# A change to a kernel

A Trainium2 kernel in raw Bass. Each change is traced through the code before it is run; then its result is given, and at the end why.

## The inputs

From the reference program:

~~~python
D_MODEL = 2048
BATCH = 1
SEQ = 256
DEPTH = 2
HEAD_DIM = 128
D_ATT = D_MODEL // 2
N_HEADS_ATT = D_ATT // HEAD_DIM
Q_BLOCK = 128
D_SC = D_MODEL // 4
N_GROUPS_SC = 4
SC_WIDTH = 3
D_CF = D_MODEL // 4
N_GROUPS_CF = 4
CF_WIDTH = 31
N_BRANCH = 3
D_FF = 4 * D_MODEL
N_IN = 3 * D_ATT + 3 * D_SC + 2 * D_CF + N_BRANCH * D_MODEL
RMS_EPS = 1e-6
LN_EPS = 1e-5
kernel_name = 'gated_parallel_hybrid_sb_conv_block'
_drawn_inputs = setup_inputs
def setup_inputs(seed: int = 0) -> dict:
    key = jax.random.key(seed)
    ks = jax.random.split(key, 20)
    f32 = jnp.float32
    def nrm(k, shape, fan_in):
        return jax.random.normal(k, shape, f32) * (fan_in ** -0.5)
    def gain(k, shape):
        return jnp.ones(shape, f32) + 0.02 * jax.random.normal(k, shape, f32)
    return {
        'x': jax.random.normal(ks[0], (BATCH, SEQ, D_MODEL), f32),
        'ln_mix_pre': gain(ks[1], (DEPTH, D_MODEL)),
        'ln_mix_post': gain(ks[2], (DEPTH, D_MODEL)),
        'ln_mlp_pre': gain(ks[3], (DEPTH, D_MODEL)),
        'ln_mlp_post': gain(ks[4], (DEPTH, D_MODEL)),
        'w_in': nrm(ks[5], (DEPTH, D_MODEL, N_IN), D_MODEL),
        'conv_a_w': nrm(ks[6], (DEPTH, SC_WIDTH, D_SC), SC_WIDTH),
        'proj_a': nrm(ks[7], (DEPTH, D_SC, D_MODEL), D_SC),
        'proj_b': nrm(ks[8], (DEPTH, D_ATT, D_MODEL), D_ATT),
        'conv_c_w': nrm(ks[9], (DEPTH, CF_WIDTH, D_CF), CF_WIDTH),
        'conv_c_b': 0.02 * jax.random.normal(ks[10], (DEPTH, D_CF), f32),
        'norm_c_g': gain(ks[11], (DEPTH, D_CF)),
        'norm_c_b': 0.02 * jax.random.normal(ks[12], (DEPTH, D_CF), f32),
        'proj_c': nrm(ks[13], (DEPTH, D_CF, D_MODEL), D_CF),
        'w_o': nrm(ks[14], (DEPTH, D_MODEL, D_MODEL), D_MODEL),
        'w_up': nrm(ks[15], (DEPTH, D_MODEL, D_FF), D_MODEL),
        'w_down': nrm(ks[16], (DEPTH, D_FF, D_MODEL), D_FF),
    }
def setup_inputs(seed=0):
    import zlib
    import numpy as np
    out = dict(_drawn_inputs(seed))
    spreads = {}
    factors = {'ln_mix_post': 2.741,
     'ln_mlp_pre': 3.016,
     'ln_mlp_post': 9.884,
     'norm_c_g': 5.07,
     'norm_c_b': 5.972}
    for name, (base, spread) in spreads.items():
        noise = np.random.default_rng([zlib.crc32(name.encode()), seed]).standard_normal(out[name].shape)
        drawn = base * np.exp(spread * noise) if base else spread * noise
        out[name] = __import__('jax').numpy.asarray(drawn.astype(out[name].dtype))
    for name, factor in factors.items():
        out[name] = (out[name] * factor).astype(out[name].dtype)
    return out
~~~

## The kernel

This version passes the check below. Parts that the changes do not touch are left out, as marked.

~~~python
from contextlib import ExitStack
import numpy as np
import concourse.bass as bass
import concourse.mybir as mybir
F32 = mybir.dt.float32
F32R = mybir.dt.float32r
ALU = mybir.AluOpType
ACT = mybir.ActivationFunctionType
P = 128
T = 256
D = 2048
DEPTH = 2
HEADS, HD = 8, 128
D_ATT, D_SC, D_CF, D_FF = D // 2, D // 4, D // 4, 4 * D
TAPS_A, TAPS_C = 3, 31
RMS_EPS, LN_EPS = 1e-6, 1e-5
SCALE = HD ** -0.5
NT = D // P
GT = 4
NG = NT // GT
GW = GT * T
KK = 4
CW = KK * GT * P
PAIRS = HEADS // 2
ZW = T + P
BIG = 3e38
G_MIX_PRE, G_MIX_POST, G_MLP_PRE = 0, NT, 2 * NT
W_A = 3 * NT
W_C = W_A + GT * TAPS_A
B_C = W_C + GT * TAPS_C
G_LN = B_C + GT
B_LN = G_LN + GT
G_MLP_POST = B_LN + GT
NPAR = G_MLP_POST + NT
C_RMS, C_LN, C_NU, C_NO, C_MASK, C_BOUND = 0, P, 2 * P, 3 * P, 4 * P, 5 * P
NCONST = 5 * P + ZW
R_HEAD = 11
R_MIX = 4 * NG
R_OUT = NG
R_MLP = 2 * NG * NG
ROUNDS = R_HEAD + R_MIX + R_OUT + R_MLP
CHUNKS = 4 * ROUNDS
HALVES = 2 * CHUNKS
HALF = CW // 2
AHEAD = 3
USES = (32, 31)
TAP_PLAN = {1: (0, 0, 2), 2: (2, 2, 1), 3: (2, 2, 1), 4: (2, 2, 1), 5: (2, 2, 1), 6: (2, 2, 1), 7: (0, 2, 2)}
def build(nc, w_stream, x_in, params_in, consts_in, y_out):
    ctx = ExitStack()
    with ctx:
        def sem(name):
            return ctx.enter_context(nc.semaphore(name))
        KB = 1024
        slab = ctx.enter_context(nc.sbuf_tensor("slab", [P, 207 * KB // 4], F32))
# ... lines 55 to 61 left out
        def at(name, shape, dt, offset):
            return nc.alloc_sbuf_tensor_at(name, shape, dt, offset=base + offset)
        raw = at("raw", [P, 4, CW], F32, region(32 * KB))
# ... lines 65 to 67 left out
        h_hi = at("h_hi", [P, NT, T], F32R, region(16 * KB))
        h_lo = at("h_lo", [P, NT, T], F32R, region(16 * KB))
# ... lines 70 to 86 left out
        ln_work = at("ln_work", [P, GW], F32, r + 4 * KB)
        g = region(20 * KB)
        slot = at("slot", [P, 5, GW], F32, g)
        PAD_C, PAD_A = TAPS_C - 1, TAPS_A - 1
# ... lines 91 to 94 left out
        TV = T + 2
        var = at("var", [P, TV], F32, region(4 * TV))
        rstd = at("rstd", [P, TV], F32, region(4 * TV))
        newton = at("newton", [P, TV], F32, region(4 * TV))
        consts = at("consts", [P, NCONST], F32, region(4 * NCONST))
        par_all = at("par_all", [P, (DEPTH + 1) * NPAR], F32, region(4 * (DEPTH + 1) * NPAR))
        par = at("par", [P, NPAR], F32, region(4 * NPAR))
        ps = ctx.enter_context(nc.psum_tensor("ps", [P, 8, 512], F32))
        def buf(b):
            return ps[:, 2 * b:2 * b + 2, :].rearrange("p b c -> p (b c)")
        scores = ps[:, 4:6, 0:ZW]
        att_out = ps[:, 6, :]
        stat = ps[:, 7, 0:TV]
        def tiles(ap):
            return ap.rearrange("p (i t) -> p i t", t=T)
        def over_tiles(ap):
            return ap.unsqueeze(1).to_broadcast([P, GT, T])
        raw_landed = [sem(f"raw_landed{c}") for c in range(4)]
        x_landed = [sem(f"x_landed{n}") for n in range(NG)]
        consts_landed = sem("consts_landed")
        params_landed = sem("params_landed")
# ... lines 116 to 118 left out
        buf_free = [sem("buf0_free"), sem("buf1_free")]
        par_ready = sem("par_ready")
        squares_ready = sem("squares_ready")
        sum_ready = sem("sum_ready")
        stat_full = sem("stat_full")
        var_ready = sem("var_ready")
        rstd_guess = sem("rstd_guess")
        h_hi_ready = sem("h_hi_ready")
        h_ready = sem("h_ready")
        x_ready = sem("x_ready")
        glu_scaled = sem("glu_scaled")
        gate_sig = sem("gate_sig")
        qk_ready = sem("qk_ready")
        v_ready = sem("v_ready")
# ... lines 133 to 160 left out
        y_gained = sem("y_gained")
# ... lines 162 to 166 left out
        def _(sp):
            def load_x(n):
                group = (slice(None), slice(n * GT, (n + 1) * GT), slice(None))
                sp.dma_start(x[group], x_in[group]).then_inc(x_landed[n], 16)
            def load_first(c):
                sp.dma_start(raw[:, c, :], w_stream[c]).then_inc(raw_landed[c], 16)
            load_first(0)
            load_x(0)
            load_first(1)
            load_x(1)
            sp.dma_start(consts[:], consts_in).then_inc(consts_landed, 16)
            for c in (2, 3):
                load_x(c)
                load_first(c)
            with sp.Fori(1, DEPTH * ROUNDS) as rnd:
                for c in range(4):
                    sp.wait_ge(lo_ready, 8 * rnd + 2 * (c - 3))
                    sp.dma_start(raw[:, c, :], w_stream[4 * rnd + c]).then_inc(raw_landed[c], 16)
            for c in range(2):
                sp.wait_ge(lo_ready, DEPTH * HALVES + 2 * (c - 3))
                sp.dma_start(raw[:, c, :], w_stream[c]).then_inc(raw_landed[c], 16)
            for c in range(NG):
                sp.wait_ge(x_ready, 2 * DEPTH * NG + c + 1)
                group = (slice(None), slice(c * GT, (c + 1) * GT), slice(None))
                sp.dma_start(y_out[group], x[group]).then_inc(stored, 16)
            sp.wait_ge(stored, 16 * NG)
        @block.gpsimd
        def _(pool):
            pool.sem_inc(sum_ready, 1)
            def sum_groups(first, groups=NG):
                for n in range(1, groups):
                    pool.wait_ge(squares_ready, first + (n + 1))
                    s = pool.tensor_tensor(slot[:, 0, :], slot[:, 0, :], slot[:, n, :], ALU.add)
                    if n < groups - 1:
                        pool.drain()
                s.then_inc(sum_ready, 1)
            with pool.Fori(0, DEPTH) as l:
                sum_groups(l * 28)
                sum_groups(l * 28 + 4, NG - 1)
                sum_groups(l * 28 + 8)
                with pool.Fori(0, NG) as quarter:
                    sum_groups(l * 28 + quarter * 4 + 12, NG - 1)
        @block.scalar
        def _(act):
            def split(l, rnd, m):
                if m % 2 == 0:
                    act.wait_ge(raw_landed[m // 2], 16 * (l * ROUNDS + rnd + 1))
                act.wait_ge(half_used, l * HALVES + rnd * 8 + (m + 1))
                act.activation(w_hi[:, m % 4, :], raw[:, m // 2, m % 2 * HALF:(m % 2 + 1) * HALF],
                               ACT.Copy).then_inc(hi_ready, 1)
            def round_(l, rnd, tail, hooks={}):
                for m in range(8):
                    if m in hooks:
                        hooks[m]()
                    ahead = m + AHEAD
                    split(l, rnd + ahead // 8, ahead % 8)
                tail()
            def full(l, rnd):
                act.wait_ge(half_used, l * HALVES + rnd * 8 + (8 + 4))
            def squares(source, n, sums):
                if n == 0:
                    act.wait_ge(sum_ready, sums + 1)
                act.activation(slot[:, n, :], source, ACT.Square).then_inc(squares_ready, 1)
            def group(a, n):
                return a[:, n * GT:(n + 1) * GT, :].rearrange("p i t -> p (i t)")
            def guess_rstd(count, r=rstd[:], w=TV):
                act.wait_ge(var_ready, count)
                act.activation(r, var[:, 0:w], ACT.Ln)
                act.drain()
                act.activation(r, r, ACT.Exp, scale=-0.5).then_inc(rstd_guess, 1)
            def gained(n, gain, ready):
                act.wait_ge(x_landed[n], 16)
                act.wait_ge(x_ready, ready + (n + 1))
                for i in range(GT):
                    t = n * GT + i
                    s = act.activation(h_hi[:, t, :], x[:, t, :], ACT.Copy, scale=par[:, gain + t:gain + t + 1])
                s.then_inc(h_hi_ready, 1)
            def ln_and_exp():
                act.preload_act_table_set("natural_log_exp_and_others")
            act.dma_start(par_all[:], params_in).then_inc(params_landed, 16)
            ln_and_exp()
            split(0, 0, 0)
            split(0, 0, 1)
            act.wait_ge(par_ready, 1)
            gained(0, G_MIX_PRE, 0)
            split(0, 0, 2)
            with act.Fori(0, DEPTH) as l:
                def groups(members, gain, sums, ready):
                    for n in members:
                        gained(n, gain, ready)
                    for n in ((0, 1) if 1 in members else members):
                        squares(group(x, n), n, sums)
                def glu_gate():
                    act.wait_ge(glu_scaled, l + 1)
                    act.activation(factor[:], factor[:], ACT.Sigmoid).then_inc(gate_sig, 1)
                def nothing():
                    return None
                args = (G_MIX_PRE, 7 * l, 2 * NG * l)
                round_(l, 0, nothing, {0: lambda: groups((1,), *args), 1: lambda: groups((2,), *args),
                                       3: lambda: groups((3,), *args)})
                round_(l, 1, nothing, {3: lambda: guess_rstd(5 * l + 1), 5: glu_gate})
                with act.Fori(2, 6) as rnd:
                    round_(l, rnd, nothing)
                def scores_to_log(p):
                    act.wait_ge(scores_full, PAIRS * l + (p + 1))
                    act.activation(att[:], scores, ACT.Abs)
                    act.drain()
                    act.activation(att[:], att[:], ACT.Exp, scale=-1.0)
                    act.drain()
                    act.activation(att[:], att[:], ACT.Ln, bias=1.0).then_inc(softplus_log, 1)
                def exponentials(p):
                    act.wait_ge(log_a_ready, PAIRS * l + (p + 1))
                    act.activation(att[:], att[:], ACT.Exp).then_inc(att_ready, 1)
                def heads_out(p):
                    act.wait_ge(out_full, PAIRS * l + (p + 1))
                    act.activation(yb_hi[:, 2 * p:2 * p + 2, :].rearrange("p i t -> p (i t)"), att_out,
                                   ACT.Copy).then_inc(yb_hi_ready, 1)
# ... lines 284 to 300 left out
                round_(l, 8, sc_c_tail, {3: lambda: scores_to_log(1), 5: lambda: exponentials(1)})
                def sc_u_late():
                    exponentials(2)
                    guess_rstd(5 * l + 2, ln_work[:, 0:T], T)
                round_(l, 9, lambda: heads_out(2), {3: lambda: scores_to_log(2), 5: sc_u_late})
                def ln_sigmoid():
                    act.wait_ge(ln_ready, l + 1)
                    act.activation(ln_work[:], conv_c[:].rearrange("p i t -> p (i t)"),
                                   ACT.Sigmoid).then_inc(ln_sig, 1)
                def sc_b_tail():
                    heads_out(3)
                    act.wait_ge(silu_ready, l + 1)
                    act.activation(group(yc_hi, 0), conv_c[:].rearrange("p i t -> p (i t)"),
                                   ACT.Copy).then_inc(yc_hi_ready, 1)
                    act.wait_ge(ya_float, l + 1)
                    act.activation(group(ya_hi, 0), conv_a[:].rearrange("p i t -> p (i t)"),
# ... lines 317 to 345 left out
                def mlp_quarter(quarter, start=None):
                    first = quarter * (2 * NG) + (R_HEAD + R_MIX + R_OUT)
                    def squared(n):
                        act.wait_ge(f_float, l * 16 + quarter * 4 + (n + 1))
                        act.activation(group(mid_hi, n), slot[:, 4, :], ACT.Square).then_inc(f_hi_ready, 1)
                    if start:
                        round_(l, first, nothing, start)
                        round_(l, first + 1, lambda: squared(1),
                               {3: lambda: guess_rstd(5 * l + 4), 5: lambda: squared(0)})
                    for n in range(2 if start else 0, NG):
                        round_(l, first + n, lambda: squared(n))
                    for n in range(NG):
                        def down():
                            act.wait_ge(y_added, l * 16 + quarter * 4 + (n + 1))
                            squares(group(y, n), n, 7 * l + quarter + 3)
                        round_(l, first + NG + n, down)
                mlp_args = (G_MLP_PRE, 7 * l + 2, 2 * NG * l + NG)
                mlp_quarter(0, {0: lambda: groups((0, 1), *mlp_args), 1: lambda: groups((2,), *mlp_args),
                                3: lambda: groups((3,), *mlp_args)})
                with act.Fori(1, NG) as quarter:
                    mlp_quarter(quarter)
                def y_times_gain(n):
                    for i in range(GT):
                        t = n * GT + i
                        s = act.activation(y[:, t, :], y[:, t, :], ACT.Copy,
                                           scale=par[:, G_MLP_POST + t:G_MLP_POST + t + 1])
                    s.then_inc(y_gained, 1)
                act.drain()
                y_times_gain(0)
                guess_rstd(5 * l + 5, rstd[:, 0:T], T)
                for n in range(1, NG):
                    y_times_gain(n)
                act.wait_ge(par_ready, l + 2)
                gained(0, G_MIX_PRE, 2 * NG * (l + 1))
        @block.vector
        def _(dve):
            def split(l, rnd, m):
                dve.wait_ge(hi_ready, l * HALVES + rnd * 8 + (m + 1))
                dve.tensor_tensor(w_lo[:, m % 4, :], raw[:, m // 2, m % 2 * HALF:(m % 2 + 1) * HALF],
                                  w_hi[:, m % 4, :].bitcast(F32), ALU.subtract).then_inc(lo_ready, 1)
            def round_(l, rnd, tail, hooks={}):
                for m in range(8):
                    if m in hooks:
                        hooks[m]()
                    ahead = m + AHEAD
                    split(l, rnd + ahead // 8, ahead % 8)
                tail()
            def nothing():
                return None
            def full(l, rnd, c=3):
                dve.wait_ge(half_used, l * HALVES + rnd * 8 + (2 * (c + 1) + 4))
            def group(a, n):
                return a[:, n * GT:(n + 1) * GT, :].rearrange("p i t -> p (i t)")
            def flat(a):
                return a[:].rearrange("p i t -> p (i t)")
            def lo(out, exact, hi):
                return dve.tensor_tensor(out, exact, hi.bitcast(F32), ALU.subtract)
            def variance(count, eps, w=TV):
                dve.wait_ge(stat_full, count)
                dve.tensor_scalar(var[:, 0:w], stat[:, 0:w], eps, None, ALU.add).then_inc(var_ready, 1)
            def refine(count, r=rstd[:], w=TV):
                dve.wait_ge(rstd_guess, count)
                dve.scalar_tensor_tensor(newton[:, 0:w], r, -0.5, r, ALU.mult, ALU.mult)
                dve.drain()
                dve.tensor_tensor(newton[:, 0:w], newton[:, 0:w], var[:, 0:w], ALU.mult)
                dve.drain()
                dve.scalar_tensor_tensor(r, newton[:, 0:w], 1.5, r, ALU.add, ALU.mult)
                dve.drain()
            def scaled(out, b, scale=1.0):
                return dve.scalar_tensor_tensor(tiles(out), tiles(buf(b)), scale, over_tiles(rstd[:, 0:T]),
                                                ALU.mult, ALU.mult)
            def gained_lo(n, gain, done):
                dve.wait_ge(h_hi_ready, done + (n + 1))
                for i in range(GT):
                    t = n * GT + i
                    s = dve.scalar_tensor_tensor(h_lo[:, t, :], x[:, t, :], par[:, gain + t:gain + t + 1],
                                                 h_hi[:, t, :].bitcast(F32), ALU.mult, ALU.subtract)
                s.then_inc(h_ready, 1)
            def residual(n):
                dve.tensor_tensor(tiles(slot[:, 4, :]), y[:, n * GT:(n + 1) * GT, :], over_tiles(rstd[:, 0:T]),
                                  ALU.mult)
                dve.drain()
                dve.tensor_tensor(group(x, n), group(x, n), slot[:, 4, :], ALU.add).then_inc(x_ready, 1)
                dve.drain()
            dve.wait_ge(params_landed, 16)
            dve.tensor_copy(par[:], par_all[:, 0:NPAR])
            dve.drain().then_inc(par_ready, 1)
            dve.sem_inc(x_ready, NG)
            split(0, 0, 0)
            split(0, 0, 1)
            gained_lo(0, G_MIX_PRE, 0)
            split(0, 0, 2)
            with dve.Fori(0, DEPTH) as l:
                dve.tensor_copy(par[:, G_MLP_POST:NPAR], par_all[:, bass.ds(l * NPAR + G_MLP_POST, NT)])
                taps_done = [0]
                def taps(count):
                    for tap in range(taps_done[0], taps_done[0] + count):
                        for i in range(GT):
# ... lines 444 to 458 left out
                def glu_gate():
                    refine(5 * l + 1)
                    full(l, 0)
                    scaled(factor[:], 0).then_inc(buf_free[0], 1)
                    dve.drain().then_inc(glu_scaled, 1)
# ... lines 464 to 469 left out
                def glu():
                    full(l, 1)
                    dve.tensor_tensor(glu_pad[:, :, PAD_C:PAD_C + T], tiles(buf(1)), tiles(factor[:]),
                                      ALU.mult).then_inc(buf_free[1], 1)
                    dve.drain()
                    taps(TAP_PLAN[1][2])
                round_(l, 0, nothing, {0: lambda: gained_lo(1, G_MIX_PRE, 8 * l), 1: lambda: gained_lo(2, G_MIX_PRE, 8 * l),
                                       3: lambda: gained_lo(3, G_MIX_PRE, 8 * l)})
                round_(l, 1, glu, {3: first_variance, 4: glu_gate, 6: gate_times_rstd})
                for i, (dst, half) in enumerate(((q, 0), (k, 0), (q, 1), (k, 1))):
                    early, late, last = TAP_PLAN[2 + i]
                    def take():
                        full(l, 2 + i)
                        scaled(group(dst, half), i % 2, SCALE if dst is q else 1.0).then_inc(buf_free[i % 2], 1)
                        taps(last)
                        dve.drain().then_inc(qk_ready, 1)
# ... lines 486 to 488 left out
                def softplus(p):
                    dve.wait_ge(softplus_log, PAIRS * l + (p + 1))
                    for e in range(2):
                        dve.scalar_tensor_tensor(soft[:, e, :], scores[:, e, :], 0.0, att[:, e, :], ALU.max, ALU.add)
                    dve.drain()
                    dve.wait_ge(consts_landed, 16)
                    for e in range(2):
                        for at_ in (0, T):
                            s = dve.tensor_tensor(soft[:, e, at_:at_ + P], soft[:, e, at_:at_ + P],
                                                  consts[:, C_MASK:C_MASK + P], ALU.mult)
                    s.then_inc(softplus_ready, 1)
# ... lines 500 to 503 left out
                def heads_lo(p):
                    dve.wait_ge(yb_hi_ready, PAIRS * l + (p + 1))
                    pair = (slice(None), slice(2 * p, 2 * p + 2), slice(None))
                    lo(yb_lo[pair].rearrange("p i t -> p (i t)"), att_out,
                       yb_hi[pair].rearrange("p i t -> p (i t)")).then_inc(yb_ready, 1)
# ... lines 509 to 516 left out
                def sc_c_late():
                    bounded(1)
                    dve.wait_ge(mean_full, l + 1)
                    dve.tensor_tensor(conv_c[:], conv_c[:], over_tiles(stat[:, 0:T]),
                                      ALU.subtract).then_inc(centred, 1)
                def sc_c_tail():
                    full(l, 8)
                    scaled(factor[:], 0).then_inc(buf_free[0], 1)
                    heads_lo(1)
                round_(l, 8, sc_c_tail, {3: lambda: softplus(1), 5: sc_c_late})
                def sc_u_mid():
                    softplus(2)
                    variance(5 * l + 2, LN_EPS, T)
                    dve.tensor_tensor(tiles(factor[:]), tiles(factor[:]), over_tiles(rstd[:, 0:T]), ALU.mult)
                    dve.drain()
                def sc_u_tail():
                    full(l, 9)
                    dve.tensor_tensor(cu_pad[:, :, PAD_A:PAD_A + T], tiles(buf(1)), tiles(factor[:]),
                                      ALU.mult).then_inc(buf_free[1], 1)
                    heads_lo(2)
                    refine(5 * l + 2, ln_work[:, 0:T], T)
                    dve.tensor_tensor(conv_c[:], conv_c[:], over_tiles(ln_work[:, 0:T]), ALU.mult)
                    dve.drain()
                    for i in range(GT):
# ... lines 541 to 543 left out
                round_(l, 9, sc_u_tail, {3: sc_u_mid, 5: lambda: bounded(2)})
                def short_conv(first, last):
                    for tap in range(first, last):
                        for i in range(GT):
# ... lines 548 to 608 left out
                    round_(l, n + (R_HEAD + R_MIX), nothing)
                variance(5 * l + 3, RMS_EPS, T)
                refine(5 * l + 3, rstd[:, 0:T], T)
                def first_groups():
                    dve.wait_ge(buf_free[0], l * USES[0] + 17)
                    residual(0)
                    residual(1)
                    gained_lo(0, G_MLP_PRE, 8 * l + 4)
                    residual(2)
                    gained_lo(1, G_MLP_PRE, 8 * l + 4)
                def next_group():
                    residual(3)
                    gained_lo(2, G_MLP_PRE, 8 * l + 4)
                def mlp_quarter(quarter, start=None):
                    first = quarter * (2 * NG) + (R_HEAD + R_MIX + R_OUT)
                    def relu(n):
                        full(l, first + n)
                        b = (n + 1) % 2
                        dve.scalar_tensor_tensor(tiles(slot[:, 4, :]), tiles(buf(b)), 0.0,
                                                 over_tiles(rstd[:, 0:T]), ALU.max,
                                                 ALU.mult).then_inc(buf_free[b], 1)
                        dve.drain().then_inc(f_float, 1)
                    def squared(n):
                        dve.wait_ge(f_hi_ready, l * 16 + quarter * 4 + (n + 1))
                        dve.tensor_tensor(slot[:, 4, :], slot[:, 4, :], slot[:, 4, :], ALU.mult)
                        dve.drain()
                        lo(group(mid_lo, n), slot[:, 4, :], group(mid_hi, n)).then_inc(f_ready, 1)
                        dve.drain()
                    def first_relu():
                        refine(5 * l + 4)
                        relu(0)
                    def clear_y(n):
                        dve.memset(group(y, n), 0.0)
                        dve.drain()
                    if start:
                        round_(l, first, nothing, start)
                        round_(l, first + 1, lambda: (relu(1), squared(1)),
                               {3: lambda: variance(5 * l + 4, RMS_EPS), 4: first_relu, 6: lambda: squared(0)})
                    for n in range(2 if start else 0, NG):
                        round_(l, first + n, lambda: (relu(n), squared(n)),
                               {3: lambda: clear_y(2 * n - 4), 5: lambda: clear_y(2 * n - 3)} if start else {})
                    for n in range(NG):
                        def down():
                            b = (n + 1) % 2
                            full(l, first + NG + n)
                            dve.tensor_tensor(group(y, n), group(y, n), buf(b), ALU.add).then_inc(buf_free[b], 1)
                            dve.drain().then_inc(y_added, 1)
                        round_(l, first + NG + n, down)
                mlp_quarter(0, {0: first_groups, 1: next_group, 3: lambda: gained_lo(3, G_MLP_PRE, 8 * l + 4)})
                with dve.Fori(1, NG) as quarter:
                    mlp_quarter(quarter)
                dve.tensor_copy(par[:, 0:G_MLP_POST], par_all[:, bass.ds((l + 1) * NPAR, G_MLP_POST)])
                dve.drain().then_inc(par_ready, 1)
                variance(5 * l + 5, RMS_EPS, T)
                refine(5 * l + 5, rstd[:, 0:T], T)
                for n in range(NG):
                    dve.wait_ge(y_gained, NG * l + (n + 1))
                    residual(n)
                    if n == 1:
                        gained_lo(0, G_MIX_PRE, 8 * (l + 1))
        @block.tensor
        def _(pe):
            pe.sem_inc(half_used, 4)
            pe.sem_inc(buf_free[0], 1)
            pe.sem_inc(buf_free[1], 1)
            def weights(c, kk, first, count):
                at_ = (kk % 2) * GT * P + first
                return slice(None), (2 * c + kk // 2) % 4, slice(at_, at_ + count)
            def chunk(n, c, out, hi, lo, tile0, first, last):
                for kk in range(KK):
                    if kk % 2 == 0:
                        pe.wait_ge(lo_ready, 2 * n + (kk // 2 + 1))
                    for i in range(GT):
                        w = weights(c, kk, i * P, P)
                        o = out[:, i * T:(i + 1) * T]
                        t = tile0 + kk
                        pe.matmul(o, w_hi[w], hi[:, t, :], start=first and kk == 0 and i % 2 == 0, stop=False,
                                  skip_group_check=True)
                        pe.matmul(o, w_hi[w], lo[:, t, :], start=False, stop=False, skip_group_check=True)
                        s = pe.matmul(o, w_lo[w], hi[:, t, :], start=False, stop=last and kk == KK - 1,
                                      skip_group_check=True)
                    if kk % 2:
                        s.then_inc(half_used, 1)
            def round_(l, rnd, b, use, hi, lo, ready=None, between=None):
                pe.wait_ge(buf_free[b], l * USES[b] + use + 1)
                n = l * CHUNKS + rnd * 4
                for c in range(4):
                    if ready:
                        pe.wait_ge(ready[0], ready[1] + (c + 1))
                    chunk(n + c, c, buf(b), hi, lo, c * KK, c == 0, c == 3)
                    if between:
                        between(c)
            def statistics(source, done):
                for i in range(GT):
                    s = pe.matmul(stat[:, 0:T], consts[:, C_LN:C_LN + P], source[:, i * T:(i + 1) * T],
                                  start=i == 0, stop=i == GT - 1)
                s.then_inc(done, 1)
            def norm_before(l, sums):
                pe.wait_ge(consts_landed, 16)
                pe.wait_ge(sum_ready, 7 * l + (sums + 1))
                for i in range(GT):
                    pe.matmul(stat[:, 0:T], consts[:, C_RMS:C_RMS + P], slot[:, 0, i * T:(i + 1) * T],
                              start=i == 0, stop=False, skip_group_check=True)
                for t in range(2):
                    for i in range(GT):
                        s = pe.matmul(stat[:, T + t:T + t + 1], slot[:, 0, i * T + t * P:i * T + (t + 1) * P],
                                      consts[:, C_RMS:C_RMS + 1], start=False, stop=i == GT - 1,
                                      skip_group_check=True)
                s.then_inc(stat_full, 1)
            def norm_after(l, sums, squared):
                pe.wait_ge(sum_ready, 7 * l + (sums + 1))
                for n in (0, NG - 1):
                    if n:
                        pe.wait_ge(squares_ready, l * 28 + squared)
                    for i in range(GT):
                        s = pe.matmul(stat[:, 0:T], consts[:, C_RMS:C_RMS + P], slot[:, n, i * T:(i + 1) * T],
                                      start=n == 0 and i == 0, stop=n > 0 and i == GT - 1)
                s.then_inc(stat_full, 1)
            with pe.Fori(0, DEPTH) as l:
                round_(l, 0, 0, 0, h_hi, h_lo, (h_ready, 8 * l))
                round_(l, 1, 1, 0, h_hi, h_lo,
                       between=lambda c: norm_before(l, 1) if c == 0 else None)
                with pe.Fori(1, 3) as i:
# ... lines 732 to 814 left out
                norm_after(l, 2, 8)
                def mlp_quarter(quarter, first_up):
                    first = quarter * (2 * NG) + (R_HEAD + R_MIX + R_OUT)
                    up = [(i, e, b) for i in range(2) for e, b in enumerate((1, 0))]
                    for i, e, b in up[first_up:]:
                        round_(l, first + (i * 2 + e), b, quarter * 4 + (i + (16, 15)[b]), h_hi, h_lo,
                               between=(lambda c: norm_before(l, 3) if c == 0 else None) if first_up and i == 0
                               else None)
                    with pe.Fori(0, 2) as i:
                        for e, b in enumerate((1, 0)):
                            round_(l, first + i * 2 + (NG + e), b, quarter * 4 + i + (18, 17)[b], mid_hi, mid_lo,
                                   (f_ready, l * 16 + quarter * 4))
                round_(l, R_HEAD + R_MIX + R_OUT, 1, 15, h_hi, h_lo, (h_ready, 8 * l + 4))
                mlp_quarter(0, 1)
                with pe.Fori(1, NG) as quarter:
                    mlp_quarter(quarter, 0)
                norm_after(l, 7, 28)
def constants():
# ... lines 833 to 836 left out
    c[:, C_NU:C_NU + P] = np.where(s >= t, -1.0, 0.0)
    c[:, C_NO:C_NO + P] = -1.0
    c[:, C_MASK:C_MASK + P] = np.where(s < t, 1.0, 0.0)
    c[:, C_BOUND:C_BOUND + ZW] = BIG
    for at in (0, T):
        c[:, C_BOUND + at:C_BOUND + at + P] = np.where(s < t, BIG, -BIG)
    return c
# ... lines 844 to 879 left out
def kernel(x, ln_mix_pre, ln_mix_post, ln_mlp_pre, ln_mlp_post, w_in, conv_a_w, proj_a, proj_b, conv_c_w,
# ... lines 881 to 898 left out
    args = [nc.dram_tensor(name, a.shape, F32, kind="ExternalInput").ap() for name, a in arrays.items()]
    y_out = nc.dram_tensor("y_out", (P, NT, T), F32, kind="ExternalOutput").ap()
# ... lines 901 to 904 left out
~~~

## The check

Each version is built for the chip and then run in the instruction-level simulator with its race detector on. The run must end, and the outputs must be finite and agree with the reference within bounds. A version can fail by a data race, a semaphore race, a deadlock, NaN or inf, wrong values, a read of memory that it has not written, or a refusal by the build. The simulator fills memory that was never written with NaN and refuses most reads of bytes that still belong to an earlier tile.

## Change 1, to the kernel above

~~~diff
--- before.py
+++ after.py
@@ -18,6 +18,7 @@
 NT = D // P
 GT = 4
 NG = NT // GT
+X_HALVES = 2 * (NG - 1)
 GW = GT * T
 KK = 4
 CW = KK * GT * P
@@ -33,7 +34,8 @@
 G_MLP_POST = B_LN + GT
 NPAR = G_MLP_POST + NT
 C_RMS, C_LN, C_NU, C_NO, C_MASK, C_BOUND = 0, P, 2 * P, 3 * P, 4 * P, 5 * P
-NCONST = 5 * P + ZW
+C_RMS_EPS, C_LN_EPS = C_BOUND + ZW, C_BOUND + ZW + 1
+NCONST = C_BOUND + ZW + 2
 R_HEAD = 11
 R_MIX = 4 * NG
 R_OUT = NG
@@ -109,6 +111,7 @@
             return ap.rearrange("p (i t) -> p i t", t=T)
         def over_tiles(ap):
             return ap.unsqueeze(1).to_broadcast([P, GT, T])
+        first_half_landed = sem("first_half_landed")
         raw_landed = [sem(f"raw_landed{c}") for c in range(4)]
         x_landed = [sem(f"x_landed{n}") for n in range(NG)]
         consts_landed = sem("consts_landed")
@@ -121,11 +124,13 @@
         squares_ready = sem("squares_ready")
         sum_ready = sem("sum_ready")
         stat_full = sem("stat_full")
-        var_ready = sem("var_ready")
         rstd_guess = sem("rstd_guess")
+        rstd_ready = sem("rstd_ready")
+        y_scaled = sem("y_scaled")
         h_hi_ready = sem("h_hi_ready")
         h_ready = sem("h_ready")
         x_ready = sem("x_ready")
+        x_last_ready = sem("x_last_ready")
         glu_scaled = sem("glu_scaled")
         gate_sig = sem("gate_sig")
         qk_ready = sem("qk_ready")
@@ -170,8 +175,9 @@
                 sp.dma_start(x[group], x_in[group]).then_inc(x_landed[n], 16)
             def load_first(c):
                 sp.dma_start(raw[:, c, :], w_stream[c]).then_inc(raw_landed[c], 16)
-            load_first(0)
             load_x(0)
+            sp.dma_start(raw[:, 0, 0:HALF], w_stream[0, :, 0:HALF]).then_inc(first_half_landed, 16)
+            sp.dma_start(raw[:, 0, HALF:CW], w_stream[0, :, HALF:CW]).then_inc(raw_landed[0], 16)
             load_first(1)
             load_x(1)
             sp.dma_start(consts[:], consts_in).then_inc(consts_landed, 16)
@@ -186,13 +192,17 @@
                 sp.wait_ge(lo_ready, DEPTH * HALVES + 2 * (c - 3))
                 sp.dma_start(raw[:, c, :], w_stream[c]).then_inc(raw_landed[c], 16)
             for c in range(NG):
-                sp.wait_ge(x_ready, 2 * DEPTH * NG + c + 1)
+                if c < NG - 1:
+                    sp.wait_ge(x_ready, 2 * DEPTH * X_HALVES + 2 * (c + 1))
+                else:
+                    sp.wait_ge(x_last_ready, 2 * DEPTH + 1)
                 group = (slice(None), slice(c * GT, (c + 1) * GT), slice(None))
                 sp.dma_start(y_out[group], x[group]).then_inc(stored, 16)
             sp.wait_ge(stored, 16 * NG)
         @block.gpsimd
         def _(pool):
             pool.sem_inc(sum_ready, 1)
+            pool.sem_inc(x_last_ready, 1)
             def sum_groups(first, groups=NG):
                 for n in range(1, groups):
                     pool.wait_ge(squares_ready, first + (n + 1))
@@ -200,16 +210,33 @@
                     if n < groups - 1:
                         pool.drain()
                 s.then_inc(sum_ready, 1)
+            def scale_y(n):
+                ys = y[:, n * GT:(n + 1) * GT, :]
+                pool.tensor_tensor(ys, ys, rstd[:, 0:T].unsqueeze(1).to_broadcast([P, GT, T]),
+                                   ALU.mult).then_inc(y_scaled, 1)
             with pool.Fori(0, DEPTH) as l:
                 sum_groups(l * 28)
                 sum_groups(l * 28 + 4, NG - 1)
+                pool.wait_ge(rstd_ready, 2 * l + 1)
+                pool.wait_ge(buf_free[0], l * USES[0] + 17)
+                for n in range(1, NG):
+                    scale_y(n)
+                pool.drain()
+                last = (slice(None), slice((NG - 1) * GT, NT), slice(None))
+                pool.tensor_tensor(x[last], x[last], y[last], ALU.add).then_inc(x_last_ready, 1)
                 sum_groups(l * 28 + 8)
                 with pool.Fori(0, NG) as quarter:
                     sum_groups(l * 28 + quarter * 4 + 12, NG - 1)
+                pool.wait_ge(rstd_ready, 2 * l + 2)
+                for n in range(1, NG):
+                    pool.wait_ge(y_gained, NG * l + (n + 1))
+                    scale_y(n)
         @block.scalar
         def _(act):
-            def split(l, rnd, m):
-                if m % 2 == 0:
+            def split(l, rnd, m, landed=None):
+                if landed:
+                    act.wait_ge(landed, 16)
+                elif m % 2 == 0:
                     act.wait_ge(raw_landed[m // 2], 16 * (l * ROUNDS + rnd + 1))
                 act.wait_ge(half_used, l * HALVES + rnd * 8 + (m + 1))
                 act.activation(w_hi[:, m % 4, :], raw[:, m // 2, m % 2 * HALF:(m % 2 + 1) * HALF],
@@ -229,31 +256,36 @@
                 act.activation(slot[:, n, :], source, ACT.Square).then_inc(squares_ready, 1)
             def group(a, n):
                 return a[:, n * GT:(n + 1) * GT, :].rearrange("p i t -> p (i t)")
-            def guess_rstd(count, r=rstd[:], w=TV):
-                act.wait_ge(var_ready, count)
-                act.activation(r, var[:, 0:w], ACT.Ln)
+            def guess_rstd(count, r=rstd[:], w=TV, eps=C_RMS_EPS):
+                act.wait_ge(stat_full, count)
+                act.activation(r, stat[:, 0:w], ACT.Ln, bias=consts[:, eps:eps + 1])
                 act.drain()
                 act.activation(r, r, ACT.Exp, scale=-0.5).then_inc(rstd_guess, 1)
-            def gained(n, gain, ready):
+            def gained(n, gain, norm):
                 act.wait_ge(x_landed[n], 16)
-                act.wait_ge(x_ready, ready + (n + 1))
-                for i in range(GT):
-                    t = n * GT + i
-                    s = act.activation(h_hi[:, t, :], x[:, t, :], ACT.Copy, scale=par[:, gain + t:gain + t + 1])
-                s.then_inc(h_hi_ready, 1)
+                for half in range(2):
+                    if n < NG - 1:
+                        act.wait_ge(x_ready, norm * X_HALVES + (2 * n + half + 1))
+                    else:
+                        act.wait_ge(x_last_ready, norm + 1)
+                    for i in range(2):
+                        t = n * GT + 2 * half + i
+                        s = act.activation(h_hi[:, t, :], x[:, t, :], ACT.Copy, scale=par[:, gain + t:gain + t + 1])
+                    s.then_inc(h_hi_ready, 1)
             def ln_and_exp():
                 act.preload_act_table_set("natural_log_exp_and_others")
             act.dma_start(par_all[:], params_in).then_inc(params_landed, 16)
             ln_and_exp()
-            split(0, 0, 0)
-            split(0, 0, 1)
             act.wait_ge(par_ready, 1)
             gained(0, G_MIX_PRE, 0)
+            split(0, 0, 0, first_half_landed)
+            split(0, 0, 1, raw_landed[0])
             split(0, 0, 2)
+            act.wait_ge(consts_landed, 16)
             with act.Fori(0, DEPTH) as l:
-                def groups(members, gain, sums, ready):
+                def groups(members, gain, sums, norm):
                     for n in members:
-                        gained(n, gain, ready)
+                        gained(n, gain, norm)
                     for n in ((0, 1) if 1 in members else members):
                         squares(group(x, n), n, sums)
                 def glu_gate():
@@ -261,7 +293,7 @@
                     act.activation(factor[:], factor[:], ACT.Sigmoid).then_inc(gate_sig, 1)
                 def nothing():
                     return None
-                args = (G_MIX_PRE, 7 * l, 2 * NG * l)
+                args = (G_MIX_PRE, 7 * l, 2 * l)
                 round_(l, 0, nothing, {0: lambda: groups((1,), *args), 1: lambda: groups((2,), *args),
                                        3: lambda: groups((3,), *args)})
                 round_(l, 1, nothing, {3: lambda: guess_rstd(5 * l + 1), 5: glu_gate})
@@ -301,7 +333,7 @@
                 round_(l, 8, sc_c_tail, {3: lambda: scores_to_log(1), 5: lambda: exponentials(1)})
                 def sc_u_late():
                     exponentials(2)
-                    guess_rstd(5 * l + 2, ln_work[:, 0:T], T)
+                    guess_rstd(5 * l + 2, ln_work[:, 0:T], T, C_LN_EPS)
                 round_(l, 9, lambda: heads_out(2), {3: lambda: scores_to_log(2), 5: sc_u_late})
                 def ln_sigmoid():
                     act.wait_ge(ln_ready, l + 1)
@@ -359,7 +391,7 @@
                             act.wait_ge(y_added, l * 16 + quarter * 4 + (n + 1))
                             squares(group(y, n), n, 7 * l + quarter + 3)
                         round_(l, first + NG + n, down)
-                mlp_args = (G_MLP_PRE, 7 * l + 2, 2 * NG * l + NG)
+                mlp_args = (G_MLP_PRE, 7 * l + 2, 2 * l + 1)
                 mlp_quarter(0, {0: lambda: groups((0, 1), *mlp_args), 1: lambda: groups((2,), *mlp_args),
                                 3: lambda: groups((3,), *mlp_args)})
                 with act.Fori(1, NG) as quarter:
@@ -376,7 +408,7 @@
                 for n in range(1, NG):
                     y_times_gain(n)
                 act.wait_ge(par_ready, l + 2)
-                gained(0, G_MIX_PRE, 2 * NG * (l + 1))
+                gained(0, G_MIX_PRE, 2 * l + 2)
         @block.vector
         def _(dve):
             def split(l, rnd, m):
@@ -402,7 +434,7 @@
                 return dve.tensor_tensor(out, exact, hi.bitcast(F32), ALU.subtract)
             def variance(count, eps, w=TV):
                 dve.wait_ge(stat_full, count)
-                dve.tensor_scalar(var[:, 0:w], stat[:, 0:w], eps, None, ALU.add).then_inc(var_ready, 1)
+                dve.tensor_scalar(var[:, 0:w], stat[:, 0:w], eps, None, ALU.add)
             def refine(count, r=rstd[:], w=TV):
                 dve.wait_ge(rstd_guess, count)
                 dve.scalar_tensor_tensor(newton[:, 0:w], r, -0.5, r, ALU.mult, ALU.mult)
@@ -414,27 +446,37 @@
             def scaled(out, b, scale=1.0):
                 return dve.scalar_tensor_tensor(tiles(out), tiles(buf(b)), scale, over_tiles(rstd[:, 0:T]),
                                                 ALU.mult, ALU.mult)
-            def gained_lo(n, gain, done):
-                dve.wait_ge(h_hi_ready, done + (n + 1))
-                for i in range(GT):
-                    t = n * GT + i
-                    s = dve.scalar_tensor_tensor(h_lo[:, t, :], x[:, t, :], par[:, gain + t:gain + t + 1],
-                                                 h_hi[:, t, :].bitcast(F32), ALU.mult, ALU.subtract)
-                s.then_inc(h_ready, 1)
-            def residual(n):
-                dve.tensor_tensor(tiles(slot[:, 4, :]), y[:, n * GT:(n + 1) * GT, :], over_tiles(rstd[:, 0:T]),
-                                  ALU.mult)
+            def gained_lo(n, gain, norm, halves=(0, 1)):
+                for half in halves:
+                    dve.wait_ge(h_hi_ready, norm * 2 * NG + (2 * n + half + 1))
+                    for i in range(2):
+                        t = n * GT + 2 * half + i
+                        s = dve.scalar_tensor_tensor(h_lo[:, t, :], x[:, t, :], par[:, gain + t:gain + t + 1],
+                                                     h_hi[:, t, :].bitcast(F32), ALU.mult, ALU.subtract)
+                    s.then_inc(h_ready, 1)
+            def first_residual():
+                for half in range(2):
+                    ys = y[:, 2 * half:2 * half + 2, :]
+                    dve.tensor_tensor(ys, ys, rstd[:, 0:T].unsqueeze(1).to_broadcast([P, 2, T]), ALU.mult)
+                    dve.drain()
+                    xs = x[:, 2 * half:2 * half + 2, :]
+                    dve.tensor_tensor(xs, xs, ys, ALU.add).then_inc(x_ready, 1)
                 dve.drain()
-                dve.tensor_tensor(group(x, n), group(x, n), slot[:, 4, :], ALU.add).then_inc(x_ready, 1)
+            def residual(n, scaled_before):
+                dve.wait_ge(y_scaled, scaled_before + n)
+                s = dve.tensor_tensor(group(x, n), group(x, n), group(y, n), ALU.add)
+                if n < NG - 1:
+                    s.then_inc(x_ready, 2)
+                else:
+                    s.then_inc(x_last_ready, 1)
                 dve.drain()
             dve.wait_ge(params_landed, 16)
             dve.tensor_copy(par[:], par_all[:, 0:NPAR])
             dve.drain().then_inc(par_ready, 1)
-            dve.sem_inc(x_ready, NG)
-            split(0, 0, 0)
-            split(0, 0, 1)
+            dve.sem_inc(x_ready, X_HALVES)
             gained_lo(0, G_MIX_PRE, 0)
-            split(0, 0, 2)
+            for m in range(AHEAD):
+                split(0, 0, m)
             with dve.Fori(0, DEPTH) as l:
                 dve.tensor_copy(par[:, G_MLP_POST:NPAR], par_all[:, bass.ds(l * NPAR + G_MLP_POST, NT)])
                 taps_done = [0]
@@ -473,8 +515,8 @@
                                       ALU.mult).then_inc(buf_free[1], 1)
                     dve.drain()
                     taps(TAP_PLAN[1][2])
-                round_(l, 0, nothing, {0: lambda: gained_lo(1, G_MIX_PRE, 8 * l), 1: lambda: gained_lo(2, G_MIX_PRE, 8 * l),
-                                       3: lambda: gained_lo(3, G_MIX_PRE, 8 * l)})
+                round_(l, 0, nothing, {0: lambda: gained_lo(1, G_MIX_PRE, 2 * l), 1: lambda: gained_lo(2, G_MIX_PRE, 2 * l),
+                                       3: lambda: gained_lo(3, G_MIX_PRE, 2 * l)})
                 round_(l, 1, glu, {3: first_variance, 4: glu_gate, 6: gate_times_rstd})
                 for i, (dst, half) in enumerate(((q, 0), (k, 0), (q, 1), (k, 1))):
                     early, late, last = TAP_PLAN[2 + i]
@@ -609,16 +651,17 @@
                     round_(l, n + (R_HEAD + R_MIX), nothing)
                 variance(5 * l + 3, RMS_EPS, T)
                 refine(5 * l + 3, rstd[:, 0:T], T)
+                dve.drain().then_inc(rstd_ready, 1)
+                def residuals(gain, norm, scaled_before):
+                    first_residual()
+                    gained_lo(0, gain, norm, (0,))
+                    residual(1, scaled_before)
+                    gained_lo(0, gain, norm, (1,))
+                    residual(2, scaled_before)
                 def first_groups():
                     dve.wait_ge(buf_free[0], l * USES[0] + 17)
-                    residual(0)
-                    residual(1)
-                    gained_lo(0, G_MLP_PRE, 8 * l + 4)
-                    residual(2)
-                    gained_lo(1, G_MLP_PRE, 8 * l + 4)
-                def next_group():
-                    residual(3)
-                    gained_lo(2, G_MLP_PRE, 8 * l + 4)
+                    residuals(G_MLP_PRE, 2 * l + 1, 6 * l)
+                    gained_lo(1, G_MLP_PRE, 2 * l + 1)
                 def mlp_quarter(quarter, start=None):
                     first = quarter * (2 * NG) + (R_HEAD + R_MIX + R_OUT)
                     def relu(n):
@@ -654,18 +697,18 @@
                             dve.tensor_tensor(group(y, n), group(y, n), buf(b), ALU.add).then_inc(buf_free[b], 1)
                             dve.drain().then_inc(y_added, 1)
                         round_(l, first + NG + n, down)
-                mlp_quarter(0, {0: first_groups, 1: next_group, 3: lambda: gained_lo(3, G_MLP_PRE, 8 * l + 4)})
+                mlp_quarter(0, {0: first_groups, 1: lambda: gained_lo(2, G_MLP_PRE, 2 * l + 1),
+                                3: lambda: gained_lo(3, G_MLP_PRE, 2 * l + 1)})
                 with dve.Fori(1, NG) as quarter:
                     mlp_quarter(quarter)
                 dve.tensor_copy(par[:, 0:G_MLP_POST], par_all[:, bass.ds((l + 1) * NPAR, G_MLP_POST)])
                 dve.drain().then_inc(par_ready, 1)
                 variance(5 * l + 5, RMS_EPS, T)
                 refine(5 * l + 5, rstd[:, 0:T], T)
-                for n in range(NG):
-                    dve.wait_ge(y_gained, NG * l + (n + 1))
-                    residual(n)
-                    if n == 1:
-                        gained_lo(0, G_MIX_PRE, 8 * (l + 1))
+                dve.drain().then_inc(rstd_ready, 1)
+                dve.wait_ge(y_gained, NG * l + 1)
+                residuals(G_MIX_PRE, 2 * l + 2, 6 * l + 3)
+                residual(NG - 1, 6 * l + 3)
         @block.tensor
         def _(pe):
             pe.sem_inc(half_used, 4)
@@ -674,9 +717,11 @@
             def weights(c, kk, first, count):
                 at_ = (kk % 2) * GT * P + first
                 return slice(None), (2 * c + kk // 2) % 4, slice(at_, at_ + count)
-            def chunk(n, c, out, hi, lo, tile0, first, last):
+            def chunk(n, c, out, hi, lo, tile0, first, last, h_before=None):
                 for kk in range(KK):
                     if kk % 2 == 0:
+                        if h_before is not None:
+                            pe.wait_ge(h_ready, h_before + (kk // 2 + 1))
                         pe.wait_ge(lo_ready, 2 * n + (kk // 2 + 1))
                     for i in range(GT):
                         w = weights(c, kk, i * P, P)
@@ -689,13 +734,14 @@
                                       skip_group_check=True)
                     if kk % 2:
                         s.then_inc(half_used, 1)
-            def round_(l, rnd, b, use, hi, lo, ready=None, between=None):
+            def round_(l, rnd, b, use, hi, lo, ready=None, between=None, h_before=None):
                 pe.wait_ge(buf_free[b], l * USES[b] + use + 1)
                 n = l * CHUNKS + rnd * 4
                 for c in range(4):
                     if ready:
                         pe.wait_ge(ready[0], ready[1] + (c + 1))
-                    chunk(n + c, c, buf(b), hi, lo, c * KK, c == 0, c == 3)
+                    chunk(n + c, c, buf(b), hi, lo, c * KK, c == 0, c == 3,
+                          None if h_before is None else h_before + 2 * c)
                     if between:
                         between(c)
             def statistics(source, done):
@@ -725,7 +771,7 @@
                                       start=n == 0 and i == 0, stop=n > 0 and i == GT - 1)
                 s.then_inc(stat_full, 1)
             with pe.Fori(0, DEPTH) as l:
-                round_(l, 0, 0, 0, h_hi, h_lo, (h_ready, 8 * l))
+                round_(l, 0, 0, 0, h_hi, h_lo, h_before=16 * l)
                 round_(l, 1, 1, 0, h_hi, h_lo,
                        between=lambda c: norm_before(l, 1) if c == 0 else None)
                 with pe.Fori(1, 3) as i:
@@ -824,7 +870,7 @@
                         for e, b in enumerate((1, 0)):
                             round_(l, first + i * 2 + (NG + e), b, quarter * 4 + i + (18, 17)[b], mid_hi, mid_lo,
                                    (f_ready, l * 16 + quarter * 4))
-                round_(l, R_HEAD + R_MIX + R_OUT, 1, 15, h_hi, h_lo, (h_ready, 8 * l + 4))
+                round_(l, R_HEAD + R_MIX + R_OUT, 1, 15, h_hi, h_lo, h_before=16 * l + 8)
                 mlp_quarter(0, 1)
                 with pe.Fori(1, NG) as quarter:
                     mlp_quarter(quarter, 0)
@@ -837,6 +883,7 @@
     c[:, C_NU:C_NU + P] = np.where(s >= t, -1.0, 0.0)
     c[:, C_NO:C_NO + P] = -1.0
     c[:, C_MASK:C_MASK + P] = np.where(s < t, 1.0, 0.0)
+    c[:, C_RMS_EPS], c[:, C_LN_EPS] = RMS_EPS, LN_EPS
     c[:, C_BOUND:C_BOUND + ZW] = BIG
     for at in (0, T):
         c[:, C_BOUND + at:C_BOUND + at + P] = np.where(s < t, BIG, -BIG)
~~~

### Trace

1. Hunks in order.
- Constants: `X_HALVES` = 6. `C_RMS_EPS` = 1024, `C_LN_EPS` = 1025, `NCONST` = 1026.
- Semaphores: `first_half_landed`, `rstd_ready`, `y_scaled` and `x_last_ready` come; `var_ready` goes.
- SP: chunk 0 loads as two halves, and the store waits change.
- Pool: `scale_y` on `y` groups 1 to 3, and one add into `x` group 3.
- ACT: `split` takes `landed`; `guess_rstd` reads `stat` (PSUM bank 7) with a bias from `consts`; `gained` signals per half group; the start order changes.
- DVE: `variance` loses its increment; `gained_lo`, `first_residual` and `residual` are rewritten; `rstd_ready` is incremented.
- PE: `h_before` waits per half chunk.
- `constants()`: two more columns.

2. Constants. `C_BOUND + ZW` = 640 + 384 = 1024, so the BIG fill covers 640 to 1023 and leaves columns 1024 and 1025 alone. ACT runs `act.wait_ge(consts_landed, 16)` before its loop, ahead of every bias read. The bias is a [P,1] fp32 operand, which ACTIVATE accepts. `consts` grows by 8 bytes a partition; the total cannot be formed because `region` and several allocations are left out.

3. Start. The first half of `raw` chunk 0 signals `first_half_landed`, the second `raw_landed[0]`. ACT splits half 0 after the first and half 1 after `raw_landed[0]` = 16. The next load of chunk 0 waits `lo_ready` ≥ 8 - 6 = 2, so both halves are consumed, and it brings `raw_landed[0]` to 32, which `16 * (l * ROUNDS + rnd + 1)` expects for round 1. ACT and DVE both do group 0 first and then splits 0, 1, 2, so their orders match.

4. `x_ready`. It starts at 6. One residual set adds 1 + 1 + 2 + 2 = 6. ACT at norm 1, group 0 waits 7 and 8; group 1 waits 9 and 10, both met by the jump from 8 to 10; group 2 waits 11 and 12. At norm 4 (last layer's end) it waits 25 and 26. SP waits 26, 28, 30, and the total is 6 + 4 * 6 = 30. The counts agree.

5. `x_last_ready`. Pool starts it at 1, then Pool and DVE alternate: 2, 3, 4, 5. ACT waits norm + 1 = 1, 2, 3, 4, and SP waits 5. Could two incrementing engines swap places? DVE's increment in `residual(NG - 1, 6 * l + 3)` follows `y_scaled` ≥ 6l + 6, which Pool gives after its own add and several drains. Pool's next add follows `rstd_ready` ≥ 2(l+1) + 1, given by DVE after its earlier increment and drain. The order is fixed.

6. `y_scaled`. Per layer 3 + 3. DVE waits 6l + 1 and 6l + 2 in the middle, 6l + 4, 6l + 5 and 6l + 6 at the end. Only Pool increments it. `rstd_ready` gets two per layer, and Pool waits 2l + 1 and 2l + 2. Both match.

7. `h_hi_ready` and `h_ready`. Each norm gives 8, each layer 16. DVE waits `norm * 2 * NG + (2 * n + half + 1)`. PE at l = 1, second norm, c = 3 waits 24 + 6 + 1 and 24 + 6 + 2 = 32, the last increment of that norm. Half 0 covers tiles 4n and 4n+1, exactly those read by kk = 0 and 1.

8. Can the interleaving lock? In the MLP start DVE runs the two x halves, low half 0, `residual(1)`, low half 1, `residual(2)`, low group 1. ACT gives h half 0 at `x_ready` 7, half 1 at 8, group 1 after 10. ACT's `squares(…, 0)` waits `sum_ready` 7l + 3, which Pool gave before waiting for `rstd_ready`. ACT's split 5 needs chunk 0 used (half_used starts at 4), and chunk 0 needs only h group 0. Split 6 needs half of chunk 1, whose h group 1 is ready in hook 0. Group 3 needs Pool's add, which needs only `rstd_ready` and `buf_free[0]`. No cycle appears. At the layer's end Pool waits for `y_gained`, which ACT issues without waiting for Pool's scaling there. No cycle there either.

9. Pool data. In the middle Pool waits `rstd_ready` and the same `buf_free[0]` value 32l + 17 that DVE waits before reading `y`. How `out_tail` writes `y` is left out. The squares of that norm precede `stat_full`, hence `rstd_ready`. Group 3 of `y` is scaled, then `pool.drain()`, then read by the add, so that read-after-write is held. `clear_y(3)` later overwrites it on DVE: DVE has passed `gained_lo(3)`, which needed ACT after `x_last_ready`. Groups 1 and 2 are covered by `y_scaled`. No GpSimd operand is in PSUM.

10. Layer end. `par[:, G_MLP_POST:NPAR]` is rewritten by DVE at the next loop top, but DVE now waits only `y_gained` NG*l + 1 directly. ACT's last gain read is reached through Pool's wait for NG*l + 4 and `y_scaled` 6l + 6. The ordering survives by transitivity.

11. Does losing `var_ready` let ACT overwrite `rstd` too early? For 5l + 1 and 5l + 4, `stat_full` needs squares of all `x` groups, so DVE's half-residual reads and Pool's scaling are over: group 3 in the middle comes after Pool's three scalings, and at the end after DVE saw them all. For 5l + 3 the `y` statistic comes from the out rounds, after the mixing that uses `rstd` (`gate` is left out). For 5l + 5 it follows the last `relu`. For 5l + 2 the target is `ln_work`, after `exponentials(2)`, whose `log_a_ready` producer is in left-out code.

12. Does `refine` still see `var`? `variance` writes it without a drain. `refine` first computes `newton` from `r` alone, then `dve.drain()`, then reads `var`. That drain sits between write and read.

13. Reuse of `stat` by PE. ACT's read ends before `rstd_guess`, which DVE's `refine` waits for, and each later `stat` write depends on DVE or ACT work after that. PE cannot overwrite early.

14. Bank 7 read by two engines. After `stat_full`, ACT does `act.activation(r, stat[:, 0:w], ACT.Ln, ...)` and DVE does `dve.tensor_scalar(var[:, 0:w], stat[:, 0:w], ...)`. Before, `var_ready` put DVE's read first; now nothing orders them at 5l + 1. The Trainium skill's PSUM page states that ScalarE and VectorE reads of one bank and quadrant at once raise a collision on the chip. At 5l + 1 both sit at hook 3 of round 1, so overlap is plausible. No data changes hands between two reads, so an ordinary race rule is not met; whether this simulator's detector counts a read pair as a bank conflict is not shown. This stays open.

15. Weighing. Every count, transitive order and new operand closes. The open item is the unordered read pair on bank 7, a fault only if the detector includes reads against reads. The riskiest new memory write is Pool's in-place scaling of `y`, closed by `pool.wait_ge(rstd_ready, 2 * l + 1)` with the `buf_free[0]` wait, and `pool.drain()` before the add. The forecast is a pass, with a bank conflict in `guess_rstd` against `variance` as the leading alternative.

Verdict before the run: it passes the check (chance of passing: 70 in 100).

### Result

The version failed with a data race.

~~~text
PsumBankConflict: PSUM bank conflict (core 0): Activation READ(ps) and the earlier DVE READ(ps) both use PSUM bank 7, partitions 0-31, and nothing orders them: the earlier instruction is DVE instruction #33 and engine Activation is only synchronized with DVE instructions through #28.
Prior Instruction I-2218 : DVE TensorScalarPtr wait:S[stat_full]>=R[DVE_tmp_2215] out=[dt.float32@var_76_set:[[258, 128], [1, 258]]] in=[dt.float32@ps_set+3584:[[4096, 128], [1, 258]], 0.000001] op0=AluOpType.add reverse0=False op1=AluOpType.bypass reverse1=False apply_transpose=False is_tensor_scalar_addr=False is_scalar_tensor_tensor=False is_tensor_tensor_scan=False negate_second_output=False 
Current Instruction I-394 : ACT Activation wait:S[stat_full]>=R[Activation_tmp_391] out=[dt.float32@rstd_77_set:[[258, 128], [1, 258]]] in=[dt.float32@ps_set+3584:[[4096, 128], [1, 258]], dt.float32@consts_79_set+1024:[[1026, 128], [1, 1]], 1, 0] func=ActivationFunctionType.Ln 
~~~

## Trying a fix

Step 14 found this: I-394 is the `Ln` of `guess_rstd` and I-2218 the add of `variance`, DVE #33 against #28. A repair must restore the deleted `var_ready` edge; the opposite order likely deadlocks at `5 * l + 2`, where `exponentials(2)` likely awaits DVE's later `bounded(2)`.

~~~diff
--- before.py
+++ after.py
@@ -125,4 +125,5 @@
         sum_ready = sem("sum_ready")
         stat_full = sem("stat_full")
+        var_ready = sem("var_ready")
         rstd_guess = sem("rstd_guess")
         rstd_ready = sem("rstd_ready")
@@ -258,5 +259,5 @@
                 return a[:, n * GT:(n + 1) * GT, :].rearrange("p i t -> p (i t)")
             def guess_rstd(count, r=rstd[:], w=TV, eps=C_RMS_EPS):
-                act.wait_ge(stat_full, count)
+                act.wait_ge(var_ready, count)
                 act.activation(r, stat[:, 0:w], ACT.Ln, bias=consts[:, eps:eps + 1])
                 act.drain()
@@ -435,5 +436,5 @@
             def variance(count, eps, w=TV):
                 dve.wait_ge(stat_full, count)
-                dve.tensor_scalar(var[:, 0:w], stat[:, 0:w], eps, None, ALU.add)
+                dve.tensor_scalar(var[:, 0:w], stat[:, 0:w], eps, None, ALU.add).then_inc(var_ready, 1)
             def refine(count, r=rstd[:], w=TV):
                 dve.wait_ge(rstd_guess, count)
~~~

`variance` increments `var_ready` on completion, and `guess_rstd` waits for it, so DVE's read of bank 7 ends first in all five norms of a layer. DVE's next read of that bank follows `rstd_guess`. The counts 5l + 1 to 5l + 5 and the wait positions match the passing kernel, while ACT keeps its direct read with the bias. One semaphore is added. The remaining risk is a fault in the Pool or half-group work that stopped runs had not reached. Chance of passing: 86 in 100.

The patched version passed the check.

The run confirms that ordering the two reads clears the fault and shows no second one; the patched version was not run on a chip. It cures by restoring the order, and gives up ACT's start at `stat_full`: the Ln again waits for DVE's add. "the opposite order likely deadlocks" rests on left-out lines and on `variance` staying in `sc_u_mid`; reading `stat` inside `refine`, after its `rstd_guess` wait, is another place. So "A repair must restore the deleted `var_ready` edge" says too much: with both reads of bank 7 kept, what must be restored is an order between the two.

## Why change 1 failed

The rule that decides is on the Trainium skill's PSUM page: two engines on one bank and quadrant need an order, reads against reads included. Before the change, ACT's Ln read `var[:, 0:w]` in SBUF, behind `var_ready`.

A chip would be harmed if the reads overlap, which the common release makes plausible: the page reports `PSUM_COLLISION`, status 1004 and mostly wrong data for the colliding readers (not run here).

The trace in hindsight. Step 14 found the exact pair and cited the page's rule, then assumed it might not count: "whether this simulator's detector counts a read pair as a bank conflict is not shown". The check names data races and runs the race detector, and the page includes reads against reads. With no order between the two instructions, a data race was the better forecast; step 15 wrongly ranked it below a pass.

Step 11 asked of the removed `var_ready` only whether `rstd` is overwritten early. The patched version brings that semaphore back in its old place, now to keep two PSUM reads apart.

The counts in steps 4, 5, 6 and 7 hold on recount.

To carry over. When a change moves an engine's input from SBUF to PSUM or drops the wait that kept it behind another engine, list every access of that bank by other engines in the same 32-partition quadrants and require an order for each pair, two reads included. One semaphore that releases both readers orders neither.
